# A change to a kernel

A Trainium2 kernel in raw Bass. Each change is traced through the code before it is run; then its result is given, and at the end why.

## The inputs

From the reference program:

~~~python
D_MODEL = 1024
BATCH = 1
SEQ = 128
DEPTH = 2
DEC_BATCH = 1
DEC_SEQ = 512
PAST_LEN = 128
GRID_W = 64
ROPE_BASE = 10000.0
EPS = 1e-6
Q_BLOCK = 128
DA_HEADS = 4
DA_DH = 64
DA_OUT = DA_HEADS * 2 * DA_DH
MLA_HEADS = 8
MLA_Q_RANK = 256
MLA_KV_RANK = 128
MLA_NOPE = 64
MLA_ROPE = 32
MLA_V = 64
MLA_OUT = MLA_HEADS * MLA_V
SWA_HEADS = 8
SWA_KV_HEADS = 2
SWA_DH = 64
WINDOW = 128
W_BLOCK = 128
SWA_OUT = SWA_HEADS * SWA_DH
IN_SIZES = (DA_OUT, DA_OUT, DA_OUT, MLA_Q_RANK, MLA_KV_RANK, MLA_ROPE,
            SWA_HEADS * SWA_DH, SWA_KV_HEADS * SWA_DH, SWA_KV_HEADS * SWA_DH)
IN_COLS = 3 * DA_OUT + MLA_Q_RANK + MLA_KV_RANK + MLA_ROPE + SWA_HEADS * SWA_DH + 2 * SWA_KV_HEADS * SWA_DH
N_EXPERTS = 16
EXPERT_FF = 1024
CAPACITY_FACTOR = 2
kernel_name = 'hybrid_flow_prefix_diffmla_swa_ec'
~~~

The reference program's inputs, by name, type and shape:

~~~text
x_prompt: float32 [1, 128, 1024]
x_sample: float32 [1, 512, 1024]
cache_da_k: float32 [1, 2, 128, 4, 128]
cache_da_v: float32 [1, 2, 128, 4, 128]
cache_mla_ckv: float32 [1, 2, 128, 128]
cache_mla_krope: float32 [1, 2, 128, 32]
cache_swa_k: float32 [1, 2, 128, 2, 64]
cache_swa_v: float32 [1, 2, 128, 2, 64]
c: float32 [1, 1024]
c_ctx: float32 [1024]
w_ada: float32 [2, 1024, 6144]
b_ada: float32 [2, 6144]
norm1: float32 [2, 1024]
norm2: float32 [2, 1024]
w_in: float32 [2, 1024, 2720]
da_lq1: float32 [2, 64]
da_lk1: float32 [2, 64]
da_lq2: float32 [2, 64]
da_lk2: float32 [2, 64]
da_subln: float32 [2, 128]
mla_q_norm: float32 [2, 256]
mla_w_qb: float32 [2, 256, 768]
mla_kv_norm: float32 [2, 128]
mla_w_kvb: float32 [2, 128, 1024]
swa_sink: float32 [2, 8]
w_gate: float32 [2, 1024, 3072]
w_br_da: float32 [2, 512, 1024]
w_br_mla: float32 [2, 512, 1024]
w_br_swa: float32 [2, 512, 1024]
w_o: float32 [2, 1024, 1024]
w_router: float32 [2, 1024, 16]
w_ff1: float32 [2, 16, 1024, 1024]
w_ff3: float32 [2, 16, 1024, 1024]
w_ff2: float32 [2, 16, 1024, 1024]
final_norm: float32 [1024]
~~~

## The kernel

This version passes the check below. Parts that the changes do not touch are left out, as marked.

~~~python
import math
from contextlib import ExitStack
import numpy as np
import concourse.bass as bass
from concourse import mybir
FP32 = mybir.dt.float32
FP32R = mybir.dt.float32r
ALU = mybir.AluOpType
ACT = mybir.ActivationFunctionType
AX = mybir.AxisListType
P = 128
D = 1024
KT = D // P
DEPTH = 2
NLAT, NPR, NCTX = 512, 128, 128
# ... lines 16 to 18 left out
LT = NLAT // P
# ... lines 20 to 34 left out
NE, FF = 16, 1024
CAP_L, CAP_P = 2 * NLAT // NE, 2 * NPR // NE
CAP = CAP_L + CAP_P
PAIRS = NE // 2
SLOTS_P = NE * CAP_P
NEG = -1.0e30
# ... lines 41 to 57 left out
def shape_constants():
# ... lines 59 to 70 left out
    before = np.where(p[None, :] >= p[:, None], 0.0, NEG)
    after = np.where(p[None, :] <= p[:, None], 0.0, NEG)
# ... lines 73 to 97 left out
def chunk_plan():
# ... lines 99 to 119 left out
    for l in range(DEPTH):
# ... lines 121 to 138 left out
        for _ in range(PAIRS * PAIR_CHUNKS):
            frees.append(len(loads))
            loads.append((l, "pair", 0, 0, 512))
# ... lines 142 to 150 left out
CHUNKS, AT, SLOT, USE = chunk_plan()
# ... lines 152 to 159 left out
DA_N, SW_N, MLA_N = TT * DA_H, TT * SW_H, TT * MH
MLA_GROUPS = 3 * MH
SW_P = SW_H // 2
SW_PAIRS = TT * SW_P
PAIR_MM, PAIR_T, PAIR_O = 6, 6, 8
MM, _mm_dense = _turns([
# ... lines 166 to 169 left out
    ("pairs", 0)])
MM["combine_p"] = _mm_dense + PAIRS * PAIR_MM
# ... lines 172 to 174 left out
TR, _t_dense = _turns([
    ("cols", 1), ("da_ctx", 1), ("da_new", 1), ("da", DA_N + TT), ("mla_ctx", 1), ("mla_new", 1),
    ("mla", MLA_N), ("sw_ctx", 1), ("sw_vt", 1), ("sw_new", 1), ("sw", SW_PAIRS), ("lg", 1), ("aff", 1), ("h_tok", TT),
    ("pos", 1), ("hot_p", 1), ("pairs", 0)])
T_AF0, T_AF1, T_SLOTS, T_BF0, T_BF1, T_GATHER = [TR["pairs"] + 2 + n for n in range(PAIR_T)]
T_LAYER = _t_dense + PAIRS * PAIR_T
OO, _o_dense = _turns([("da", DA_N), ("mla", MLA_GROUPS), ("sw", SW_PAIRS), ("pairs", 0)])
O_LAYER = _o_dense + PAIRS * PAIR_O
# ... lines 183 to 211 left out
UNITS = 2
SPLITS = 4
UK = HALF // UNITS
PAIR_UNITS = PAIR_CHUNKS * UNITS
JOB_UNITS = 4 * UNITS
USED_PAIR = PAIR_UNITS - 6
# ... lines 218 to 225 stand in the diff
    return MM["pairs"] + q
def mla_s(i):
    h, t = divmod(i, TT)
# ... lines 229 to 253 left out
def build(nc, a):
    ctx = ExitStack()
    with ctx:
# ... lines 257 to 268 left out
        ctx.enter_context(nc.sbuf_tensor("arena", [P, ARENA], FP32))
        place["end"] = 0
        def sem(name):
            return ctx.enter_context(nc.semaphore(name))
# ... lines 273 to 276 left out
        tok = merged[:, :, :].rearrange("p k t -> p (k t)").rearrange("p (t c) -> p t c", c=D)
# ... lines 278 to 284 left out
        tmp = [sb(f"tmp{i}", [P, T]) for i in range(3)]
        rstd = tmp_r = sb("rstd", [P, T])
# ... lines 287 to 289 left out
        mod = sb("mod", [P, 48, 2])
# ... lines 291 to 338 left out
        ye_ptok = view(0, 2, D)
        w_lo = [rounded(f"w_lo{i}", "scratch", 2048 + i * UK * 512, [P, UK, 512]) for i in range(SPLITS)]
        w_hi = [rounded(f"w_hi{i}", "h", i * UK * 512, [P, UK, 512]) for i in range(SPLITS)]
# ... lines 342 to 344 left out
        hid_hi = [rounded("hida_hi", "h", 2 * CHUNK, [P, KT, P]), rounded("hidb_hi", "merged", 3 * D, [P, KT, P])]
        hid_lo = [rounded("hida_lo", "scratch", 10496, [P, KT, P]), rounded("hidb_lo", "merged", 4 * D, [P, KT, P])]
        ye_hi = rounded("ye_hi", "scratch", 11520, [P, D])
        ye_lo = rounded("ye_lo", "pt", 0, [P, D])
        ye_pr = view(12544, D)
        hot = view(13568, LT, 2, CAP_L)
        slot_of = view(14080, LT, PAIRS * 3)
# ... lines 352 to 354 left out
        flat = merged[:, :, :].rearrange("p k t -> p (k t)")
        x_rows, tokens = flat[:, 0:D], flat[:, 2 * D:2 * D + NLAT]
# ... lines 357 to 365 left out
        mm = [ctx.enter_context(nc.psum_tensor(f"mm{i}", [P, 1024], FP32)) for i in range(2)]
        tp = ctx.enter_context(nc.psum_tensor("tp", [P, 1024], FP32))
        oo = [ctx.enter_context(nc.psum_tensor(f"oo{i}", [P, 512], FP32)) for i in range(2)]
# ... lines 369 to 371 left out
        mm_empty = [sem(f"mm{i}_empty") for i in range(2)]
        t_full, t_empty = sem("t_full"), sem("t_empty")
        o_full = [sem(f"o{i}_full") for i in range(2)]
        o_empty = [sem(f"o{i}_empty") for i in range(2)]
# ... lines 376 to 401 left out
        ada_full, ada_read, ada_turned, ada_done = (sem("ada_full"), sem("ada_read"), sem("ada_turned"),
                                                    sem("ada_done"))
        lg_ready, lg_e, aff_ready, pos_ready = sem("lg_ready"), sem("lg_e"), sem("aff_ready"), sem("pos_ready")
        hotp_ready, hot_ready = sem("hotp_ready"), sem("hot_ready")
# ... lines 406 to 411 stand in the diff
        ye_stored, ye_back, ye_done = sem("ye_stored"), sem("ye_back"), sem("ye_done")
        ye_hi_ready = sem("ye_hi_ready")
        y_ready, y_sent = sem("y_ready"), sem("y_sent")
        def mm_count(l, j, e):
            n = l * MM_USES[j % 2] + j // 2 + 1
            return n if e is None else n + e * (PAIR_MM // 2)
        def t_count(l, j, e):
            n = l * T_LAYER + (T_BEFORE + j + 1)
            return n if e is None else n + e * PAIR_T
        def o_count(l, j, e):
            n = l * O_USES[j % 2] + j // 2 + 1
            return n if e is None else n + e * (PAIR_O // 2)
        def wait_mm_full(eng, l, j, e=None):
            eng.wait_ge(mm_full[j % 2], mm_count(l, j, e))
        def wait_mm_empty(eng, l, j, e=None):
            eng.wait_ge(mm_empty[j % 2], mm_count(l, j, e))
        def wait_mm_read(eng, l, j, e=None):
            eng.wait_ge(mm_empty[j % 2], mm_count(l, j, e) + 1)
# ... lines 430 to 435 left out
        def wait_o_full(eng, l, j, e=None):
            eng.wait_ge(o_full[j % 2], o_count(l, j, e))
        def wait_o_empty(eng, l, j, e=None):
            eng.wait_ge(o_empty[j % 2], o_count(l, j, e))
        def wait_o_read(eng, l, j, e=None):
            eng.wait_ge(o_empty[j % 2], o_count(l, j, e) + 1)
# ... lines 442 to 447 left out
        def sw_tiles(t):
            if t == PRT:
                return [PRT + 1], P
            before, after = [t - 1] * (t > 0), [t + 1] * (t < LT - 1)
            return before + [t, LT] + after, 0 if before else P
# ... lines 453 to 461 left out
        def wait_chunk(eng, i, e=None):
            n = USE[i] if e is None else USE[i] + e * (PAIR_CHUNKS // RING)
            eng.wait_ge(slot_in[SLOT[i]], 16 * n)
        def pair_part(l, e, m):
# ... lines 466 to 471 stand in the diff
            begin, copied, turned, kept = [[[] for _ in range(KT)] for _ in range(4)]
            for mb in range(2):
                for i, n in enumerate(gate_blocks(l, g, mb)):
                    for step, table in enumerate((begin, copied, turned, kept)):
# ... lines 476 to 479 left out
        def _(sp):
# ... lines 481 to 499 left out
            for l in range(DEPTH):
# ... lines 501 to 517 left out
                def load(i):
                    of, kind, k0, c0, width = CHUNKS[i]
                    sp.wait_ge(chunks_free, i + 1)
                    sp.dma_start(chunk_target(kind, chunk(i), width),
                                 chunk_source(of, kind, k0, c0, width)).then_inc(slot_in[SLOT[i]], 16)
# ... lines 523 to 541 left out
                for i in range(AT[l, "sw_kv"], AT[l, "pairs"] - 1):
# ... lines 543 to 546 left out
                load(AT[l, "pairs"] - 1)
                with sp.Fori(0, PAIRS) as e:
                    i = AT[l, "pairs"]
# ... lines 550 to 565 left out
        @block.gpsimd
        def _(pool):
            pool.sem_inc(chunks_free, RING)
            pool.sem_inc(small_free, 1)
# ... lines 570 to 575 stand in the diff
                    pool.sem_inc(chunks_free, n)
                def ada_consumed(blocks):
                    for n in blocks:
                        pool.wait_ge(ada_full, n + 1)
                        pool.sem_inc(chunks_free, 2)
# ... lines 581 to 585 left out
                def da_mix(i):
# ... lines 587 to 590 left out
                    pool.tensor_tensor(p1, p1, p2, ALU.add).then_inc(p_mixed, 1)
                def da_square(t):
                    pool.wait_ge(da_kept, l * DA_N + DA_H * (t + 1))
                    pool.tensor_tensor(tmp[t % 2][:, 0:512], da_o[:, t, :], da_o[:, t, :], ALU.mult)\
# ... lines 595 to 626 left out
                consumed(MM["o"] + 3, 2)
                consumed(MM["o"] + 7, 2)
                def fetch(of):
                    pool.wait_ge(slots_ready, l * PAIRS + of + 1)
# ... lines 631 to 638 stand in the diff
                            fetch(e + 1)
# ... lines 640 to 648 stand in the diff
            pe.wait_ge(x_in, 32)
            for t in range(TT):
                pe.wait_ge(t_empty, t + 1)
                for k in range(KT):
                    last = pe.transpose(tp[:, k * P:(k + 1) * P], tok[:, t, k * P:(k + 1) * P], ident)
                last.then_inc(t_full, 1)
            def product(out, lhs, rhs, terms, before=None):
                for n in range(terms):
                    if before is not None:
                        before(n)
# ... lines 659 to 662 left out
            def norm_of_x(l, turn, n):
                pe.wait_ge(sum_ready, n)
                wait_mm_empty(pe, l, turn)
                for lo, hi in ((0, 512), (512, T)):
                    last = pe.matmul(mm[turn % 2][:, lo:hi], ones, tmp[2][:, lo:hi], start=True, stop=True)
                last.then_inc(mm_full[turn % 2], 1)
            def norm_sum(l, turn, sq0, used0, tiles):
                wait_mm_empty(pe, l, turn)
                for k in range(tiles):
                    pe.wait_ge(sq_ready, l * PER_LAYER["sq_ready"] + (sq0 + k + 1))
                    for lo, hi in ((0, 512), (512, T)):
                        last = pe.matmul(mm[turn % 2][:, lo:hi], ones, tmp[k % 2][:, lo:hi],
# ... lines 675 to 681 left out
            def ada_begin(n):
                if n >= 2:
                    pe.wait_ge(ada_done, n - 1)
                for half in range(2):
                    i = AT["ada", n] + half
                    wait_chunk(pe, i)
                    for kk in range(HALF):
                        last = pe.matmul(oo[n % 2][32 * kk:32 * (kk + 1), 0:512], c_t[:, half * HALF + kk, :],
# ... lines 690 to 692 left out
            def ada_turn(n):
                pe.wait_ge(ada_read, n + 1)
                for m in range(4):
                    last = pe.matmul(oo[n % 2][:, 2 * m:2 * m + 2], ada_sum[:, m * P:(m + 1) * P], c_("parts"),
                                     start=(m == 0), stop=(m == 3), skip_group_check=True)
                last.then_inc(ada_turned, 1)
            def product_h(l, q, before=None):
# ... lines 700 to 702 left out
                for half in range(2):
                    u = 2 * q + half
                    pe.wait_ge(dw_ready, l * 2 * H_N + (u + 1))
                    for kk in range(HALF):
                        k = half * HALF + kk
                        if before is not None:
                            before(k)
# ... lines 710 to 759 left out
            for l in range(DEPTH):
# ... lines 761 to 841 left out
                def da_turned():
# ... lines 843 to 845 left out
                    wait_o_read(pe, l, OO["da"] + DA_N - 2)
                    wait_o_read(pe, l, OO["da"] + DA_N - 1)
# ... lines 848 to 943 left out
                def mla_turned():
                    wait_o_read(pe, l, OO["mla"] + MLA_GROUPS - 2)
                    wait_o_read(pe, l, OO["mla"] + MLA_GROUPS - 1)
# ... lines 947 to 1019 left out
                def sw_turned():
                    wait_o_read(pe, l, OO["sw"] + SW_PAIRS - 2)
                    wait_o_read(pe, l, OO["sw"] + SW_PAIRS - 1)
# ... lines 1023 to 1083 left out
                def find_slots(turn, e, of):
                    pe.wait_ge(hot_ready, l * PAIRS + of + 1)
                    wait_t_empty(pe, l, turn, e)
                    for t in range(LT):
                        last = pe.matmul(tp[:, 0:3], hot[:, t, :, :].rearrange("p a s -> p (a s)"),
                                         slot_of[:, t, bass.ds(3 * of, 3)], start=(t == 0), stop=(t == LT - 1))
                    last.then_inc(t_full, 1)
                def turn_rows(turn, e, of):
                    pe.wait_ge(x_rows_in, 16 * (l * PAIRS + of + 1))
# ... lines 1093 to 1096 left out
                def combine(k, of):
                    if k == 0:
                        pe.wait_ge(ye_done, l * PAIRS + of + 1)
                    j = OO["pairs"] + k
                    wait_o_empty(pe, l, j, of)
                    for i, y in enumerate((ye_lo, ye_hi)):
                        last = pe.matmul(oo[j % 2][:, :], y[:, k * P:(k + 1) * P], hot_t[:, :],
                                         start=(i == 0), stop=(i == 1))
                    last.then_inc(o_full[j % 2], 1)
                def beside(n, e, last_pair):
                    if n == TURN_AT[AF0]:
                        turn_hidden(AF0, T_AF0, e)
                    elif n == TURN_AT[AF1]:
                        turn_hidden(AF1, T_AF1, e)
                    elif n == TURN_AT[BF0]:
                        turn_hidden(BF0, t_bf0(last_pair), e)
                    elif n == TURN_AT[BF1]:
                        turn_hidden(BF1, t_bf0(last_pair) + 1, e)
                    elif n == SLOTS_AT and not last_pair:
                        find_slots(T_SLOTS, e, e + 1)
                    elif n == ROWS_AT and not last_pair:
                        turn_rows(T_GATHER, e, e + 1)
                def job(q, e, last_pair, before=None):
# ... lines 1120 to 1122 left out
                    j = job_turn(q)
                    out = mm[j % 2]
                    wait_mm_empty(pe, l, j, e)
                    for c in range(JOB_UNITS):
                        n = JOB_UNITS * q + c
                        if before is not None and COMBINE_AT <= n < COMBINE_AT + KT:
                            combine(n - COMBINE_AT, before)
                        beside(n, e, last_pair)
                        pe.wait_ge(w_ready, pair_part(l, e, n))
                        bank = (c // (2 * UNITS)) * 512
                        for kk in range(UK):
                            k = (c % (2 * UNITS)) * UK + kk
                            for i, (a_, b_) in enumerate(((hi, w_lo), (lo, w_hi), (hi, w_hi))):
                                last = pe.matmul(out[0:rows_, bank:bank + 512], a_[:, k, 0:rows_],
                                                 b_[n % SPLITS][:, kk, :], start=(k == 0 and i == 0),
                                                 stop=(k == KT - 1 and i == 2))
                        last.then_inc(mm_full[j % 2] if c == JOB_UNITS - 1 else w_used, 1)
                def turn_hidden(q, turn, e):
# ... lines 1141 to 1146 stand in the diff
                                            hid[0:rows_, (4 * n + k) * P:(4 * n + k + 1) * P],
                                            ident[0:rows_, 0:rows_])
                    last.then_inc(t_full, 1)
                def pair(e, before=None, last_pair=False):
                    pe.wait_ge(xe_ready, l * PAIRS + e + 1)
                    for q in (AF0, AF1, BF0, BF1):
                        job(q, e, last_pair, before)
                    wait_t_read(pe, l, T_AF1, e)
                    job(AO, e, last_pair)
                    wait_t_read(pe, l, t_bf0(last_pair) + 1, e)
                    job(BO, e, last_pair)
                find_slots(TR["pairs"], None, 0)
                turn_rows(TR["pairs"] + 1, None, 0)
                pair(0)
                with pe.Fori(1, PAIRS - 1) as e:
                    pair(e, e - 1)
                pair(PAIRS - 1, PAIRS - 2, True)
                for k in range(KT):
                    combine(k, PAIRS - 1)
# ... lines 1166 to 1181 left out
        def _(act):
            def copy(out, in_, scale=1.0):
                return act.activation(out, in_, ACT.Copy, scale=scale)
            def squares(l, tiles, sq0, used0, src):
                for k in range(tiles):
                    if k >= 2:
                        act.wait_ge(sq_used, l * PER_LAYER["sq_used"] + (used0 + k - 1))
                    act.activation(tmp[k % 2][:, :], src(k), ACT.Square).then_inc(sq_ready, 1)
            def squares_of_x(l, sq0, used0, tile_ready):
                for k in range(KT):
# ... lines 1192 to 1194 left out
                    act.activation(tmp[k % 2 if k else 2][:, :], x[:, k, :], ACT.Square).then_inc(sq_ready, 1)
            def first_rstd(l, n):
                act.wait_ge(var_ready, l * PER_LAYER["var_ready"] + (n + 1))
                act.activation(rstd[:, :], tmp[2][:, :], ACT.Ln)
                act.drain()
                act.activation(rstd[:, :], rstd[:, :], ACT.Exp, scale=-0.5).then_inc(r0_ready, 1)
            def shifts(l, n, shift):
                for k in range(KT):
                    act.wait_ge(scaled, l * PER_LAYER["scaled"] + (n * KT + k + 1))
                    act.activation(h[:, k, 0:NLAT], h[:, k, 0:NLAT], ACT.Identity, bias=mod[:, shift + k, 0:1])
                    act.activation(h[:, k, NLAT:T], h[:, k, NLAT:T], ACT.Identity, bias=mod[:, shift + k, 1:2])\
# ... lines 1206 to 1217 left out
            def ada_copy(n):
# ... lines 1219 to 1221 left out
                copy(ada_sum[:, :], oo[n % 2][:, :]).then_inc(ada_read, 1)
            def gates(l, g, turn, turned, q0):
                _, copied, _, _ = ada_plan(l, g)
                for m in range(KT):
# ... lines 1226 to 1233 left out
                    act.activation(tmp[m % 2][:, :], h_out(j), ACT.Exp, scale=-1.0).then_inc(mm_empty[j % 2], 1)
# ... lines 1235 to 1241 left out
            for l in range(DEPTH):
# ... lines 1243 to 1265 left out
                for t in range(TT):
                    j = MM["da_v"] + t
                    wait_mm_full(act, l, j)
                    copy(da_v[:, t if t < LT else PRT + 1, :], mm[j % 2][:, 0:512]).then_inc(mm_empty[j % 2], 1)
                for m in range(4):
# ... lines 1271 to 1273 left out
                    copy(da_q[:, m, :], h_out(j), DH ** -0.5).then_inc(mm_empty[j % 2], 1)
                for m in range(4):
# ... lines 1276 to 1280 left out
                    copy(da_k[:, m, T:KEYS], h_out(j)[:, NLAT:T]).then_inc(mm_empty[j % 2], 1)
# ... lines 1282 to 1294 left out
                def da_exps(i):
# ... lines 1296 to 1301 left out
                    act.sem_inc(da_summed, 1)
# ... lines 1303 to 1307 left out
                wait_o_full(act, l, OO["da"] + DA_N - 1)
# ... lines 1309 to 1319 left out
                for m in range(2):
# ... lines 1321 to 1323 left out
                    copy(cq[:, m, :], h_out(j)).then_inc(mm_empty[j % 2], 1)
# ... lines 1325 to 1328 left out
                copy(ckv[:, T:KEYS], h_out(j)[:, NLAT:T]).then_inc(mm_empty[j % 2], 1)
# ... lines 1330 to 1333 left out
                copy(ml_k[0][MNOPE:MQ, T:KEYS], h_out(j)[0:MROPE, NLAT:T]).then_inc(mm_empty[j % 2], 1)
                act.drain()
                squares(l, 2, KT, KT - 1, lambda k: cq[:, k, :])
                def sw_q_in(m):
# ... lines 1338 to 1341 left out
                    copy(sw_q[:, m, :], h_out(j), DH ** -0.5).then_inc(mm_empty[j % 2], 1)
# ... lines 1343 to 1346 left out
                act.activation(tmp[0][:, NLAT:T], ckv[:, T:KEYS], ACT.Square).then_inc(sq_ready, 1)
# ... lines 1348 to 1351 left out
                for t in range(KEY_TILES):
                    j = MM["mla_v"] + t
                    wait_mm_full(act, l, j)
                    copy(ml_v[:, t, :], mm[j % 2][:, 0:512]).then_inc(mm_empty[j % 2], 1)
# ... lines 1356 to 1361 left out
                def head_in(hd, piece):
                    j = mla_prep(hd, piece)
                    wait_mm_full(act, l, j)
                    if piece == 0:
                        copy(ml_q[hd % 2][0:MQ, :], mm[j % 2][0:MQ, 0:T], MQ ** -0.5).then_inc(mm_empty[j % 2], 1)
                    else:
                        copy(ml_k[hd % 2][0:MNOPE, :], mm[j % 2][0:MNOPE, 0:KEYS]).then_inc(mm_empty[j % 2], 1)
# ... lines 1369 to 1374 left out
                for s in range(MLA_N + 2):
                    if s < MLA_N:
# ... lines 1377 to 1383 left out
                        act.sem_inc(mm_empty[j % 2], 1)
                    if s >= 2 and (s - 2) % TT in (0, 2, PRT):
                        mla_turn_even(s - 2)
                wait_o_full(act, l, OO["mla"] + MLA_GROUPS - 1)
# ... lines 1388 to 1396 left out
                copy(sw_kraw[:, T:KEYS], h_out(j)[:, NLAT:T]).then_inc(mm_empty[j % 2], 1)
                j = SW_V
                wait_mm_full(act, l, j)
                copy(sw_vraw, h_out(j)).then_inc(mm_empty[j % 2], 1)
# ... lines 1401 to 1410 left out
                def sw_exps(u):
# ... lines 1412 to 1420 left out
                    act.sem_inc(mm_empty[j % 2], 1)
                    act.sem_inc(sw_summed, 1)
# ... lines 1423 to 1431 left out
                wait_o_full(act, l, OO["sw"] + SW_PAIRS - 1)
# ... lines 1433 to 1446 left out
                for g in range(2):
                    j = MM["gather_p"] + g
                    wait_mm_full(act, l, j)
                    copy(xe_p[:, 4 * g:4 * g + 4, :],
# ... lines 1451 to 1462 stand in the diff
                                act.wait_ge(w_used, pair_used(l, e, p))
                        if u == 0:
                            wait_chunk(act, i, e)
                        copy(w_hi[m % SPLITS][:, :, :], chunk(i)[:, u * UK:(u + 1) * UK, :])\
                            .then_inc(w_hi_ready, 1)
# ... lines 1468 to 1472 left out
                def hi_of_prompt(of):
                    for half in range(2):
                        last = copy(x_hi[half][:, :, PR_OF[half]],
                                    xe_p[:, :, bass.ds(CAP_P * (2 * of + half), CAP_P)])
                    last.then_inc(xhi_ready, 1)
                def silu(q, e, last_pair):
                    j = job_turn(q)
                    rows_ = ROWS_OF[q // 2]
                    wait_mm_full(act, l, j, e)
                    act.activation(tmp[q % 2][0:rows_, 0:512], mm[j % 2][0:rows_, 0:512], ACT.Silu)\
# ... lines 1483 to 1489 left out
                def outputs(q, e, last_pair):
                    half = q - AO
                    j = job_turn(q)
                    wait_mm_full(act, l, j, e)
                    if half == 0:
                        act.wait_ge(ye_stored, 32 * (l * PAIRS + e) + 32)
                    copy(ye_pr[PR_OF[half], :], mm[j % 2][PR_OF[half], :])
                    copy(ye_hi[LAT_OF[half], :], mm[j % 2][LAT_OF[half], :], aff_slot[LAT_OF[half], :])\
                        .then_inc(ye_hi_ready, 1)
                    act.drain()
# ... lines 1500 to 1506 stand in the diff
                            silu(AF0, e, last_pair)
                        if n == after(TURN_AT[AF0]):
                            hi_of_hidden(AF0, T_AF0, e)
                        if n == 9:
                            silu(AF1, e, last_pair)
                        if n == after(TURN_AT[AF1]):
                            hi_of_hidden(AF1, T_AF1, e)
                        if n == 13:
                            silu(BF0, e, last_pair)
                        if n == after(TURN_AT[BF0]):
                            hi_of_hidden(BF0, t_bf0(last_pair), e)
                        if n == 17:
                            silu(BF1, e, last_pair)
                        if n == after(TURN_AT[BF1]):
                            hi_of_hidden(BF1, t_bf0(last_pair) + 1, e)
                        if n == after(ROWS_AT) and not last_pair:
                            hi_of_tokens(T_GATHER, e)
                            hi_of_prompt(e + 1)
                        if n == 21:
                            outputs(AO, e, last_pair)
                hi_of_chunk(0, 0)
                hi_of_chunk(1, 0)
                hi_of_tokens(TR["pairs"] + 1, None)
                hi_of_prompt(0)
                pair(0)
                with act.Fori(1, PAIRS - 1) as e:
                    act.activation(stat[0:1, 62:63], const[0:1, 0:1], ACT.Silu)
                    pair(e, e - 1)
                pair(PAIRS - 1, PAIRS - 2, True)
                outputs(BO, PAIRS - 1, True)
                act.wait_ge(ye_stored, 32 * PAIRS * l + (32 * PAIRS + 32))
# ... lines 1538 to 1546 left out
            act.sem_inc(y_ready, 2)
        @block.vector
        def _(dve):
            def tt(out, in0, in1, op):
                return dve.tensor_tensor(out, in0, in1, op)
            def ts(out, in0, s1, op0, s2=None, op1=None):
                if op1 is None:
# ... lines 1554 to 1558 left out
            def refine_rstd(l, turn, n, width):
                wait_mm_full(dve, l, turn)
                ts(tmp[2][:, :], mm[turn % 2][:, 0:T], 1.0 / width, ALU.mult, EPS, ALU.add).then_inc(var_ready, 1)
                dve.drain()
                dve.sem_inc(mm_empty[turn % 2], 1)
                dve.wait_ge(r0_ready, l * PER_LAYER["r0_ready"] + (n + 1))
                tt(tmp[2][:, :], tmp[2][:, :], rstd[:, :], ALU.mult)
                dve.drain()
                tt(tmp[2][:, :], tmp[2][:, :], rstd[:, :], ALU.mult)
                dve.drain()
                ts(tmp[2][:, :], tmp[2][:, :], -0.5, ALU.mult, 1.5, ALU.add)
                dve.drain()
                tt(rstd[:, :], rstd[:, :], tmp[2][:, :], ALU.mult)
                dve.drain()
            def add_squares(l, k, sq0):
                dve.wait_ge(sq_ready, l * PER_LAYER["sq_ready"] + (sq0 + k + 1))
                tt(tmp[2][:, :], tmp[2][:, :], tmp[k % 2][:, :], ALU.add).then_inc(sq_used, 1)
                dve.drain()
                if k == KT - 1:
                    dve.sem_inc(sum_ready, 1)
            def scale_h(n):
                for k in range(KT):
                    for lo, hi, g in groups:
                        last = stt(h[:, k, lo:hi], x[:, k, lo:hi], gain[:, n, k, g:g + 1], rstd[:, lo:hi],
                                   ALU.mult, ALU.mult)
                    last.then_inc(scaled, 1)
            def rope(l, j, dst, rows_, cos, sin, t_):
                wait_mm_full(dve, l, j)
                tt(t_[rows_, 0:NLAT], mm[j % 2][rows_, 0:NLAT], sin, ALU.mult).then_inc(mm_empty[j % 2], 1)
# ... lines 1588 to 1597 left out
            def ada_keep(n):
# ... lines 1599 to 1601 left out
                tt(mod[:, 4 * b:4 * b + 4, :], oo[n % 2][:, 0:8].rearrange("p (m g) -> p m g", g=2),
                   cols[:, row:row + 4].unsqueeze(2).to_broadcast([P, 4, 2]), ALU.add).then_inc(ada_done, 1)
# ... lines 1604 to 1608 left out
            def merge(l, g, turn, first, q0):
                _, _, _, kept = ada_plan(l, g)
                for m in range(KT):
# ... lines 1612 to 1630 left out
                    dve.sem_inc(mm_empty[j % 2], 1)
                dve.sem_inc(merged_ready, 1)
# ... lines 1633 to 1644 left out
            dve.sem_inc(x_ready, 1)
            dve.sem_inc(layer_free, 1)
            for l in range(DEPTH):
# ... lines 1648 to 1650 left out
                dve.sem_inc(t_empty, 1)
                dve.sem_inc(cols_ready, 1)
# ... lines 1653 to 1666 left out
                dve.tensor_reduce(lam[:, 0:2], bc[:, 0:4 * DH].rearrange("p (g d) -> p g d", g=2)[:, :, 0:DH],
                                  AX.X, ALU.add).then_inc(lam_e, 1)
# ... lines 1669 to 1700 left out
                def da_maxima(i):
                    maps, width = da_maps(i)
                    zero = const[:, CONST["mask"][0] + P:CONST["mask"][0] + P + 1].to_broadcast([P, width])
                    for m in range(2):
# ... lines 1705 to 1713 left out
                        dve.sem_inc(mm_empty[j % 2], 1)
# ... lines 1715 to 1720 left out
                def da_keep(i):
# ... lines 1722 to 1724 left out
                    ts(da_o[:, t, hd * P:(hd + 1) * P], oo[o % 2][:, 0:P], da_slot(i, "inv", 0), ALU.mult)\
                        .then_inc(o_empty[o % 2], 1)
                    dve.drain()
                    dve.sem_inc(da_kept, 1)
# ... lines 1729 to 1744 left out
                ts(da_ss, da_ss, 1.0 / P, ALU.mult, EPS, ALU.add).then_inc(rs_ln, 1)
# ... lines 1746 to 1779 left out
                def rope_head(hd, part):
                    j = mla_prep(hd, 2)
                    t_, q_ = tmp[j % 2][r32, 0:NLAT], ml_q[hd % 2][r32, 0:NLAT]
                    if part == 0:
                        wait_mm_full(dve, l, j)
                        tt(t_, mm[j % 2][r32, 0:NLAT], c_("sin32", r32), ALU.mult).then_inc(mm_empty[j % 2], 1)
                    else:
                        tt(q_, q_, c_("cos32", r32), ALU.mult)
                        dve.drain()
                        tt(q_, q_, t_, ALU.add).then_inc(mq_roped, 1)
# ... lines 1790 to 1795 left out
                def mla_keep(i):
# ... lines 1797 to 1804 left out
                    last.then_inc(o_empty[o % 2], 1)
# ... lines 1806 to 1866 left out
                def sw_keep(u):
# ... lines 1868 to 1870 left out
                    dve.tensor_copy(sw_q[:, p, t * P:(t + 1) * P], oo[o % 2][:, 0:P]).then_inc(o_empty[o % 2], 1)
# ... lines 1872 to 1881 left out
                dve.sem_inc(small_free, 1)
                lo_of_tile(l, H_AT["sw_gate"])
                merge(l, 2, MM["sw_out"], False, H_AT["sw_gate"])
                for m in range(KT):
# ... lines 1886 to 1892 left out
                    last.then_inc(mm_empty[j % 2], 1)
# ... lines 1894 to 1896 left out
                dve.sem_inc(x_ready, 1)
# ... lines 1898 to 1905 left out
                dve.tensor_copy(lgt_e[e16, :], mm[j % 2][e16, 0:T]).then_inc(mm_empty[j % 2], 1)
# ... lines 1907 to 1913 left out
                dve.sem_inc(lg_ready, 1)
                dve.wait_ge(lg_e, l + 1)
                dve.tensor_reduce(stat[:, 0:TT], aff[:, :, :], AX.X, ALU.add)
# ... lines 1917 to 1933 left out
                for lo, hi, _ in groups:
                    dve.tensor_tensor_scan(cum_e[e16, lo:hi], ones_e[e16, lo:hi], mask_e[e16, lo:hi], 0.0,
                                           ALU.mult, ALU.add)
# ... lines 1937 to 1939 left out
                ts(cum_e[e16, :], cum_e[e16, :], -1.0, ALU.add).then_inc(pos_ready, 1)
# ... lines 1941 to 1951 left out
                def select(of):
                    for half in range(2):
                        last = tt(hot[:, :, half, :], c_("iota").unsqueeze(1).to_broadcast([P, LT, CAP_L]),
                                  pos_t[:, 0:LT, bass.ds(2 * of + half, 1)].to_broadcast([P, LT, CAP_L]),
                                  ALU.is_equal)
                    if not isinstance(of, int) or of > 0:
                        last.then_inc(hot_ready, 1)
                def slots(turn, e, of):
# ... lines 1960 to 1967 left out
                    dve.sem_inc(slots_ready, 1)
                def spread(k, of):
                    j = OO["pairs"] + k
                    wait_o_full(dve, l, j, of)
                    stt(x[:, k, 0:NLAT], oo[j % 2][:, :], mod[:, 40 + k, 0:1], x[:, k, 0:NLAT], ALU.mult, ALU.add)\
                        .then_inc(o_empty[j % 2], 1)
                def outputs(q, e, last_pair):
                    half = q - AO
                    j = job_turn(q)
                    rows_ = LAT_OF[half]
                    dve.wait_ge(ye_hi_ready, (l * PAIRS + e) * 2 + (half + 1))
                    stt(ye_lo[rows_, :], mm[j % 2][rows_, :], aff_slot[rows_, :], f(ye_hi[rows_, :]),
                        ALU.mult, ALU.subtract).then_inc(mm_empty[j % 2], 1)
# ... lines 1981 to 1992 stand in the diff
                def lo_of_tokens(turn, e, of):
                    dve.wait_ge(xhi_ready, (l * PAIRS + of) * 2 + 1)
                    v = tp[:, :].rearrange("p (k s) -> p k s", k=KT)
                    for half in range(2):
# ... lines 1997 to 2000 left out
                def lo_of_prompt(of):
                    dve.wait_ge(xhi_ready, (l * PAIRS + of) * 2 + 2)
                    for half in range(2):
                        cs = PR_OF[half]
                        last = tt(x_lo[half][:, :, cs], xe_p[:, :, bass.ds(CAP_P * (2 * of + half), CAP_P)],
                                  f(x_hi[half][:, :, cs]), ALU.subtract)
                    dve.drain()
                    dve.sem_inc(xe_ready, 1)
                def hidden(q, e, last_pair):
                    j = job_turn(q)
                    rows_ = ROWS_OF[q // 2]
# ... lines 2012 to 2020 stand in the diff
                    dve.wait_ge(hid_hi_ready, (l * PAIRS + e) * 4 + (q + 1))
                    tt(hid_lo[q // 2][:, 4 * n:4 * n + 4, 0:rows_],
                       tp[:, 0:512].rearrange("p (k s) -> p k s", k=4)[:, :, 0:rows_],
# ... lines 2024 to 2030 stand in the diff
                        if n == 5:
                            hidden(AF0, e, last_pair)
                        if n == after(TURN_AT[AF0]):
                            lo_of_hidden(AF0, e)
                        if n == 8 and not last_pair:
                            select(e + 1)
# ... lines 2037 to 2042 stand in the diff
                            slots(T_SLOTS, e, e + 1)
                        if n == 13:
                            hidden(BF0, e, last_pair)
                        if n == after(TURN_AT[BF0]):
                            lo_of_hidden(BF0, e)
                        if n == 17:
                            hidden(BF1, e, last_pair)
                        if n == after(TURN_AT[BF1]):
                            lo_of_hidden(BF1, e)
                        if n == after(ROWS_AT) and not last_pair:
                            lo_of_tokens(T_GATHER, e, e + 1)
                            lo_of_prompt(e + 1)
                        if n == 21:
                            outputs(AO, e, last_pair)
                select(0)
                for t in range(LT):
                    at = slot_of[:, t, :].rearrange("p (e c) -> p e c", c=3)
                    dve.tensor_copy(at[:, :, 1:3], aff[:, t, :].rearrange("p (e c) -> p e c", c=2))
                    dve.tensor_copy(at[:, :, 0:1], c_("tok_id")[:, t:t + 1].unsqueeze(1).to_broadcast([P, PAIRS, 1]))
                dve.drain()
                dve.sem_inc(hot_ready, 1)
                slots(TR["pairs"], None, 0)
                dve.tensor_copy(aff_slot, aff_next)
                lo_of_chunk(0, 0)
                lo_of_chunk(1, 0)
                dve.wait_ge(tokens_in, l * 16 + 16)
                lo_of_tokens(TR["pairs"] + 1, None, 0)
                lo_of_prompt(0)
                pair(0)
                with dve.Fori(1, PAIRS - 1) as e:
# ... lines 2073 to 2078 stand in the diff
                j = MM["combine_p"]
                wait_mm_full(dve, l, j)
                for k in range(KT):
                    stt(x[:, k, NLAT:T], mm[j % 2][:, k * P:(k + 1) * P], mod[:, 40 + k, 1:2], x[:, k, NLAT:T],
                        ALU.mult, ALU.add)
                dve.drain()
                for s in (mm_empty[j % 2], x_ready, layer_free):
                    dve.sem_inc(s, 1)
            for k in range(1, KT):
                add_squares(DEPTH, k, 0)
            refine_rstd(DEPTH, 0, 0, D)
            for k in range(KT):
                last = stt(h[:, k, :], x[:, k, :], col("final", k), rstd[:, :], ALU.mult, ALU.mult)
# ... lines 2092 to 2098 left out
_OUTS = [("y_prompt", (1, NPR, D)), ("y_sample", (1, NLAT, D)),
# ... lines 2100 to 2102 left out
def kernel(**inputs):
# ... lines 2104 to 2115 left out
    a["h_rows"] = nc.dram_tensor("h_rows", (NLAT, D), FP32, kind="Internal").ap()
    a["ye_pr"] = nc.dram_tensor("ye_pr_rows", (NE, CAP_P, D), FP32, kind="Internal").ap()
# ... lines 2118 to 2120 left out
~~~

## The check

Each version is built for the chip and then run in the instruction-level simulator with its race detector on. The run must end, and the outputs must be finite and agree with the reference within bounds. A version can fail by a data race, a semaphore race, a deadlock, NaN or inf, wrong values, a read of memory that it has not written, or a refusal by the build. The simulator fills memory that was never written with NaN and refuses most reads of bytes that still belong to an earlier tile. The race detector takes semaphore waits and drains, with what follows from them, as order. Queue order serves between TensorE's matmuls and transposes, except in the row-tile case below; on another engine it does not order a compute instruction's write after an earlier compute instruction's read, whatever the distance. It also counts as data races, when nothing orders them, two engines on one PSUM bank and 32-partition quadrant, reads included; two matmuls from different row tiles of one tiling mode into one bank and quadrant; and two Pool instructions in which different Q7 cores both read or both write the same 16 partitions, the cores being counted from each operand's start partition. A wait on an engine's compute instruction covers its earlier compute instructions. Most reads of SBUF or PSUM bytes last written under another tensor's name are refused, padding included.

## Change 1, to the kernel above

~~~diff
--- before.py
+++ after.py
@@ -218,8 +218,9 @@
 LAYER_UNITS = PAIRS * PAIR_UNITS
 LAYER_USED = PAIRS * USED_PAIR
 COMBINE_AT = JOB_UNITS
-TURN_AT = [JOB_UNITS * (q + 1) + 2 for q in range(4)]
-SLOTS_AT, ROWS_AT = TURN_AT[1] + 2, TURN_AT[3] + 4
+TURN_AT = [JOB_UNITS * (q + 1) + 4 for q in range(4)]
+SLOTS_AT, ROWS_AT = TURN_AT[1] + 2, TURN_AT[3] + 2
+SPREADS = (PAIRS - 1) * KT
 def after(unit):
     return (unit + SPLITS - 2) // UNITS
 def job_turn(q):
@@ -406,6 +407,7 @@
         rows_stored, tokens_in, slots_ready, x_rows_in = (sem("rows_stored"), sem("tokens_in"), sem("slots_ready"),
                                                           sem("x_rows_in"))
         pool_waited = sem("pool_waited")
+        spread_in, spread_done = sem("spread_in"), sem("spread_done")
         xhi_ready, xe_ready = sem("xhi_ready"), sem("xe_ready")
         w_hi_ready, w_ready, w_used = sem("w_hi_ready"), sem("w_ready"), sem("w_used")
         silu_out, hid_ready, hid_hi_ready = sem("silu_out"), sem("hid_ready"), sem("hid_hi_ready")
@@ -466,6 +468,8 @@
             return l * LAYER_UNITS + e * PAIR_UNITS + (m + 1)
         def pair_used(l, e, p):
             return l * LAYER_USED + e * USED_PAIR + (p - p // JOB_UNITS + 1)
+        def spread_at(k):
+            return (tmp[2], rstd)[k % 2][:, 0:NLAT]
         def t_bf0(last_pair):
             return T_BF0 - 1 if last_pair else T_BF0
         def ada_plan(l, g):
@@ -570,6 +574,7 @@
             for s in (*mm_empty, t_empty, *o_empty):
                 pool.sem_inc(s, 1)
             pool.sem_inc(ye_stored, 32)
+            pool.sem_inc(spread_done, 2)
             for l in range(DEPTH):
                 def consumed(turn, n, e=None):
                     wait_mm_full(pool, l, turn, e)
@@ -631,8 +636,16 @@
                     pool.sem_inc(pool_waited, 1)
                     pool.indirect_dma_start(x_rows, None, a["h_rows"], bass.IndirectOffsetOnAxis(slot_row, 0))\
                         .then_inc(x_rows_in, 16)
-                def pair(e, last_pair=False):
+                def spread(k, of):
+                    pool.wait_ge(spread_in, l * SPREADS + of * KT + (k + 1))
+                    pool.sem_inc(pool_waited, 1)
+                    pool.tensor_tensor(x[:, k, 0:NLAT], x[:, k, 0:NLAT], spread_at(k), ALU.add).then_inc(spread_done, 1)
+                def pair(e, before=None, last_pair=False):
                     for n in range(PAIR_CHUNKS):
+                        if before is not None:
+                            for m in (UNITS * n, UNITS * n + 1):
+                                if 0 <= m - SPLITS - COMBINE_AT < KT:
+                                    spread(m - SPLITS - COMBINE_AT, before)
                         pool.wait_ge(w_ready, pair_part(l, e, n * UNITS + UNITS - 1))
                         pool.sem_inc(chunks_free, 1)
                         if n == after(SLOTS_AT) + 1 and not last_pair:
@@ -640,9 +653,10 @@
                 pool.wait_ge(rows_stored, 16 * LT * (l + 1))
                 pool.dma_start(tokens, a["const"][:, CONST_COLS:]).then_inc(tokens_in, 16)
                 fetch(0)
-                with pool.Fori(0, PAIRS - 1) as e:
-                    pair(e)
-                pair(PAIRS - 1, True)
+                pair(0)
+                with pool.Fori(1, PAIRS - 1) as e:
+                    pair(e, e - 1)
+                pair(PAIRS - 1, PAIRS - 2, True)
         @block.tensor
         def _(pe):
             pe.wait_ge(const_in, 16)
@@ -1141,6 +1155,7 @@
                     half, n = q // 2, q % 2
                     rows_ = ROWS_OF[half]
                     pe.wait_ge(hid_ready, (l * PAIRS + e) * 4 + (q + 1))
+                    pe.sem_inc(mm_empty[job_turn(q) % 2], 1)
                     wait_t_empty(pe, l, turn, e)
                     for k in range(4):
                         last = pe.transpose(tp[:, k * P:k * P + rows_],
@@ -1451,12 +1466,20 @@
                          mm[j % 2][:, :].rearrange("p (k s) -> p k s", k=4)).then_inc(mm_empty[j % 2], 1)
                 wait_t_full(act, l, TR["hot_p"])
                 copy(hotw_pt.rearrange("p g s -> p (g s)"), tp[:, 0:2 * P]).then_inc(t_empty, 1)
-                def hi_of_chunk(n, e, last_pair=False):
+                def spread(k, of):
+                    j = OO["pairs"] + k
+                    act.wait_ge(spread_done, l * SPREADS + of * KT + (k + 1))
+                    wait_o_full(act, l, j, of)
+                    copy(spread_at(k), oo[j % 2][:, :], mod[:, 40 + k, 0:1]).then_inc(o_empty[j % 2], 1)
+                    act.sem_inc(spread_in, 1)
+                def hi_of_chunk(n, e, before=None):
                     i = AT[l, "pairs"] + n
                     for u in range(UNITS):
                         m = UNITS * n + u
                         p = m - SPLITS
                         if p >= 0:
+                            if before is not None and 0 <= p - COMBINE_AT < KT:
+                                spread(p - COMBINE_AT, before)
                             if p % JOB_UNITS == JOB_UNITS - 1:
                                 wait_mm_full(act, l, job_turn(p // JOB_UNITS), e)
                             else:
@@ -1500,7 +1523,7 @@
                     act.dma_start(a["ye_pr"][2 * e + half], ye_pr[PR_OF[half], :]).then_inc(ye_stored, 16)
                 def pair(e, before=None, last_pair=False):
                     for n in range(2, PAIR_CHUNKS if last_pair else PAIR_CHUNKS + 2):
-                        hi_of_chunk(n, e, last_pair)
+                        hi_of_chunk(n, e, before)
                         if n == 2 and before is not None:
                             outputs(BO, before, False)
                         if n == 5:
@@ -1981,12 +2004,10 @@
                     if half == 1:
                         dve.drain()
                         dve.sem_inc(ye_done, 1)
-                def lo_of_chunk(n, e, before=None):
+                def lo_of_chunk(n, e):
                     i = AT[l, "pairs"] + n
                     for u in range(UNITS):
                         m = UNITS * n + u
-                        if before is not None and 0 <= m - SPLITS - COMBINE_AT < KT:
-                            spread(m - SPLITS - COMBINE_AT, before)
                         dve.wait_ge(w_hi_ready, pair_part(l, e, m))
                         tt(w_lo[m % SPLITS][:, :, :], chunk(i)[:, u * UK:(u + 1) * UK, :],
                            f(w_hi[m % SPLITS][:, :, :]), ALU.subtract).then_inc(w_ready, 1)
@@ -2012,9 +2033,7 @@
                     n = q % 2
                     dve.wait_ge(silu_out, (l * PAIRS + e) * 4 + (q + 1))
                     tt(hid[0:rows_, n * 512:(n + 1) * 512], mm[j % 2][0:rows_, 512:1024], tmp[n][0:rows_, 0:512],
-                       ALU.mult).then_inc(mm_empty[j % 2], 1)
-                    dve.drain()
-                    dve.sem_inc(hid_ready, 1)
+                       ALU.mult).then_inc(hid_ready, 1)
                 def lo_of_hidden(q, e):
                     rows_ = ROWS_OF[q // 2]
                     n = q % 2
@@ -2024,7 +2043,7 @@
                        f(hid_hi[q // 2][:, 4 * n:4 * n + 4, 0:rows_]), ALU.subtract).then_inc(t_empty, 1)
                 def pair(e, before=None, last_pair=False):
                     for n in range(2, PAIR_CHUNKS if last_pair else PAIR_CHUNKS + 2):
-                        lo_of_chunk(n, e, before)
+                        lo_of_chunk(n, e)
                         if n == 2 and before is not None:
                             outputs(BO, before, False)
                             dve.tensor_copy(aff_slot, aff_next)
@@ -2037,6 +2056,8 @@
                         if n == 9:
                             hidden(AF1, e, last_pair)
                         if n == after(TURN_AT[AF1]):
+                            if before is not None:
+                                wait_o_full(dve, l, OO["pairs"] + KT - 1, before)
                             ts(hot_t[:, :], tokens, slot_tok, ALU.is_equal)
                             lo_of_hidden(AF1, e)
                         if n == after(SLOTS_AT) and not last_pair:
@@ -2073,6 +2094,7 @@
                     pair(e, e - 1)
                 pair(PAIRS - 1, PAIRS - 2, True)
                 outputs(BO, PAIRS - 1, True)
+                dve.wait_ge(spread_done, (l + 1) * SPREADS + 2)
                 for k in range(KT):
                     spread(k, PAIRS - 1)
                 dve.drain()
~~~

### Trace

1. The hunks, in order.
 - Constants: `TURN_AT` becomes [12, 20, 28, 36] (was [10, 18, 26, 34]), `SLOTS_AT` 22 (was 20), `ROWS_AT` stays 38, and `SPREADS` = 56.
 - New semaphores `spread_in` and `spread_done`; `spread_at(k)` names `tmp[2]` or `rstd`, columns 0:512.
 - Pool: a start credit of 2 on `spread_done`, a new `spread` that adds into `x`, and `pair(0)` peeled from the loop.
 - PE: `turn_hidden` increments `mm_empty`.
 - ACT: new `spread` reads `oo`, writes `spread_at(k)`, increments `o_empty` and `spread_in`; `hi_of_chunk` takes `before`.
 - DVE: `lo_of_chunk` loses its spread; `hidden` increments `hid_ready` on the product and loses a drain; `hot_t` gains a wait; the tail waits on `spread_done`.

2. Turn positions. Six jobs of `JOB_UNITS` = 8 make 48 units and 24 chunks. `after` gives 7, 11, 15, 19 for the four turns, 12 for the slots and 20 for the rows. The order on `tp` stays AF0, AF1, slots, BF0, BF1, gather. Does each producer come early enough? `hidden(AF0)` runs at DVE n = 5 and the turn at unit 12; AF1 is at 9 against 20, BF0 at 13 against 28, BF1 at 17 against 36. Pool fetches at n = 13, after `slots` at n = 12 on DVE. The order holds.

3. `mm_empty` from PE. `hid_ready` is reached after `silu` on ACT read columns 0:512 (through `silu_out`) and DVE read 512:1024. Job BF0 starts at unit 16 and needs AF0's release, given at 12; BF1 at 24 needs the one at 20; AO at 32 needs 28; BO at 40 needs 36. One release per job remains, as before. Could two increments of one semaphore meet a wait in either order? Each follows the `mm_full` of its own use, which PE issues only after the preceding release, so the chain is single.

4. `hidden` without its drain. `then_inc(hid_ready, 1)` sits on the instruction that writes `hid`, so PE's transposes see finished data. After AF0 and AF1, `tmp[n]` is rewritten by ACT two jobs later, after `mm_full` of a job that waited for PE's release, hence after the DVE read. `hid` columns are rewritten by `hidden(BF0)` behind the same chain. No later DVE read depends on the lost drain.

5. `hot_t`. The write at n = 11 must follow PE's `combine(7, before)`. The old spread on DVE waited for it; the new `wait_o_full(dve, l, OO["pairs"] + KT - 1, before)` does so now, and the earlier combines complete first on PE. `slot_tok` is read by that `ts` and may be rewritten by `slots` at n = 12. Between them `lo_of_hidden(AF1)` increments `t_empty`, PE's slot turn waits for it, and `slots` depends on that turn. The body of `slots` is left out at its first lines, but its place on `tp` rests on this turn.

6. Counts of the spread. Pool starts `spread_done` at 2. ACT for layer 0, pair 0 waits: k = 0 needs 1, k = 1 needs 2, k = 2 needs 3, which Pool's spread 0 supplies; k = 7 needs 8, supplied by spread 5. Thus `spread_at(k)` is free two turns later. Pool's waits on `spread_in` are 1 to 8 for pair 0, and 49 to 56 for pair 6. Layer 1's first ACT wait is 57 = 2 + 55, past the last use of `tmp[2]` (spread 54 counted from 0). The tail waits 58 and then 114, all Pool adds included.

7. Could the three engines lock? ACT calls `spread(0)` at m = 12, n = 6, and `spread(7)` at m = 19, n = 9. It needs PE at unit p = m - 4; PE calls `combine` before waiting for that unit's weights, and units below p have already been split. `combine(k)` for k ≥ 2 needs `o_empty` from spread k - 2, already issued on ACT. `ye_done` comes from DVE at n = 2. Pool at n = 6 to 9 waits for spreads that ACT makes around the same chunk, having freed all earlier chunks; ACT's chunk 7 does not need chunk 7 freed. The last pair has `before` = 6, and pair 7's own spread remains on DVE. No cycle appears.

8. Legality and neighbours. `copy(spread_at(k), oo[j % 2][:, :], mod[:, 40 + k, 0:1])` reads 512 PSUM columns on ACT, with a per-partition scale. Pool's add touches only `x` and SBUF scratch, so its ban on PSUM is kept. The operands are [128, 512].

9. Handing the scratch from ACT to Pool. The lines are `copy(spread_at(k), ...).then_inc(o_empty[j % 2], 1)` and then `act.sem_inc(spread_in, 1)`. The increment on the copy itself is `o_empty`, which PE waits on. Pool waits only on `spread_in` and then reads `spread_at(k)` in its `tensor_tensor`. Does the `spread_in` increment show that the copy finished? The Trainium skill's PSUM page says a standalone increment is no completion signal, since the sequencer waits only for earlier instructions to be dispatched; the page puts the increment on the producer or on a drain. No `act.drain()` stands between these lines. The printed code elsewhere keeps one for a second semaphore: `dve.drain()` then `dve.sem_inc(da_kept, 1)` after `then_inc(o_empty...)`, and in `refine_rstd` before `mm_empty`.

10. Does another path close it? For k = 0, Pool's wait for `spread_in` ≥ 1 is met by that bare increment. `pool.sem_inc(pool_waited, 1)` is Pool's own and adds nothing about ACT. PE's wait on `o_empty` for k + 2 does cover the copy, but Pool takes nothing from PE before reading. The wait on `w_ready` comes after the spreads and leads back to ACT only through other work. The rule that a wait covers earlier instructions helps if it applies to an engine's instruction; this increment is the sequencer's. So ACT's write of `tmp[2]` or `rstd` and Pool's read have no order, in each of the 56 spreads per layer.

11. Remaining places. `x` passes from DVE to Pool by way of `ye_done`, PE and ACT, and back by `spread_done` at the tail. Successive Pool adds into one `x[:, k]` are tied through `spread_done`, ACT and `spread_in`. Those close.

12. Weighing. Counts, turns and releases hold; the unordered copy and add is present on every schedule, from the first spread in pair 1, and a detector that honours drains and semaphores should report it before values are compared. The residual doubt is whether the bare increment is credited with the copy ahead of it. The forecast is a data race between ACT's scratch write and Pool's read.

Verdict before the run: it fails with a data race (chance of passing: 20 in 100).

### Result

The version failed with a data race.

~~~text
RaceCondition: Single-core race (core 0)
READ(tmp2_72) without proper synchronization with prior op WRITE(tmp2_72) which is Activation instruction #570, but this READ is only synchronized with Activation instructions through #568.
Prior Instruction I-15489 : ACT Activation wait:S[o0_full]>=R[Activation_tmp_15486] out=[dt.float32@tmp2_72_set:[[640, 128], [1, 512]]] in=[dt.float32@oo0_set:[[512, 128], [1, 512]], 0, dt.float32@mod_77_set+80:[[96, 128], [1, 1]], 0] func=ActivationFunctionType.Copy  update:S[o0_empty]++1
Current Instruction I-1110 :  PL TensorTensor out=[dt.float32@x_55_set:[[5120, 128], [1, 512]]] in=[dt.float32@x_55_set:[[5120, 128], [1, 512]], dt.float32@tmp2_72_set:[[640, 128], [1, 512]]] op=AluOpType.add  update:S[spread_done]++1
~~~

## Trying a fix

Steps 9 and 10 found this. I-15489 is ACT's `copy` in `spread`, Activation #570, incrementing only `o0_empty`; I-1110 is Pool's add reading `tmp2_72`, ordered only through #568. The bare `spread_in` increment needs a preceding drain, which leaves the `o_empty` release on the copy.

~~~diff
--- before.py
+++ after.py
@@ -1472,4 +1472,5 @@
                     wait_o_full(act, l, j, of)
                     copy(spread_at(k), oo[j % 2][:, :], mod[:, 40 + k, 0:1]).then_inc(o_empty[j % 2], 1)
+                    act.drain()
                     act.sem_inc(spread_in, 1)
                 def hi_of_chunk(n, e, before=None):
~~~

The drain makes `spread_in` follow the finished copy, for both `tmp[2]` and `rstd`, so Pool's add is ordered after ACT's write. No count changes, and the drain waits only for ACT's own earlier work, so it adds no cycle. What remains is a fault hidden behind this one: the moved `mm_empty` release, the lost drain in `hidden`, or an ordering that rests on left-out lines of `slots`. The printed waits appear to close these. Chance of passing: 85 in 100.

The patched version passed the check.

The run confirms that the drain orders ACT's scratch write before Pool's read, and no second fault showed; it was not run on a chip. This cures the fault and keeps the whole change. The drain covers ACT's earlier instructions too. The moved `mm_empty` release and the drain dropped from `hidden` passed with the rest, but no run tested them alone.

## Why change 1 failed

The deciding rule is on the Trainium skill's PSUM page: a standalone increment is no completion signal, and the increment belongs on the producing instruction or on a drain. The check also takes an increment behind a drain, as in the patch, and one on a later engine instruction of the same engine. A chip would be harmed too, since Pool could add stale scratch into `x`. Before the change DVE's single `stt` read `oo` and updated `x`, and carried `o_empty` itself, so no result passed through scratch to another engine.

The trace in hindsight. Steps 9 and 10 decided it and hold. Step 5 leaned on the left-out opening of `slots`. Step 3's pairing of jobs with banks follows from the printed body of `job_turn`, `return MM["pairs"] + q`, if the job names, whose values are left out, are numbered in the order of the jobs. The doubt in step 12, whether a bare increment is credited with the copy before it, is settled: it is not. That each spread of a layer races is likely, but the message names one. The patched version ran to the end, with the counts of step 6 and the waits of step 7 unchanged.

To carry over. When a change hands an engine's result to a new consumer, check that the semaphore this consumer waits on is incremented by the producing instruction itself, by a later engine instruction of the same engine, after a drain, or behind a wait that covers the producing instruction, on another engine too; without a drain or such a wait, a bare increment beside a `then_inc` on another semaphore does not show completion.
